# A change to a kernel

A Trainium2 kernel in raw Bass. Each change is traced through the code before it is run; then its result is given, and at the end why.

## The inputs

From the reference program:

~~~python
D_MODEL = 1024
BATCH = 1
SEQ = 1024
DEPTH = 1
MEM_LEN = 256
HEAD_DIM = 64
EPS = 1e-6
N_LRU_HEADS = 6
D_LRU = N_LRU_HEADS * HEAD_DIM
CONV_WIDTH = 4
LRU_C = 8.0
N_SWA_HEADS = 6
N_SWA_KV = 2
SWA_GROUP = N_SWA_HEADS // N_SWA_KV
D_SWA = N_SWA_HEADS * HEAD_DIM
D_SWA_KV = N_SWA_KV * HEAD_DIM
WINDOW = 128
BLOCK = 128
N_MEM_HEADS = 4
D_MEM = N_MEM_HEADS * HEAD_DIM
D_MIX = D_LRU + D_SWA + D_MEM
D_IN = 2 * D_LRU + D_SWA + 2 * D_SWA_KV + D_MEM
N_EXPERTS = 32
TOP_K = 4
D_FF = D_MODEL
SWIGLU_ALPHA = 1.702
SWIGLU_LIMIT = 7.0
MOE_BLOCK = 128
kernel_name = "hymba_style_rglru_swa_sink_mem_moe"
_drawn_inputs = setup_inputs
def setup_inputs(seed: int = 0) -> dict:
    key = jax.random.key(seed)
    ks = jax.random.split(key, 32)
    f32 = jnp.float32
    L = DEPTH
    def nrm(k, shape, scale):
        return jax.random.normal(k, shape, f32) * scale
    def gain(k, shape):
        return 1.0 + 0.05 * jax.random.normal(k, shape, f32)
    u = jax.random.uniform(ks[8], (L, D_LRU), f32, 0.9, 0.999)
    a0 = u ** (1.0 / LRU_C)
    lam = jnp.log(a0) - jnp.log1p(-a0)
    return {
        "x": jax.random.normal(ks[0], (BATCH, SEQ, D_MODEL), f32),
        "mem": jax.random.normal(ks[1], (BATCH, MEM_LEN, D_MODEL), f32),
        "g_mix": gain(ks[2], (L, D_MODEL)),
        "w_in": nrm(ks[3], (L, D_MODEL, D_IN), D_MODEL ** -0.5),
        "conv_w": nrm(ks[4], (L, CONV_WIDTH, D_LRU), CONV_WIDTH ** -0.5),
        "conv_b": nrm(ks[5], (L, D_LRU), 0.02),
        "lru_wa": nrm(ks[6], (L, N_LRU_HEADS, HEAD_DIM, HEAD_DIM), HEAD_DIM ** -0.5),
        "lru_ba": nrm(ks[7], (L, D_LRU), 0.02),
        "lru_wx": nrm(ks[9], (L, N_LRU_HEADS, HEAD_DIM, HEAD_DIM), HEAD_DIM ** -0.5),
        "lru_bx": nrm(ks[10], (L, D_LRU), 0.02),
        "lru_lambda": lam,
        "q_norm_swa": gain(ks[11], (L, HEAD_DIM)),
        "k_norm_swa": gain(ks[12], (L, HEAD_DIM)),
        "swa_sinks": nrm(ks[13], (L, N_SWA_HEADS), 0.5),
        "g_mem": gain(ks[14], (L, D_MODEL)),
        "w_mem_kv": nrm(ks[15], (L, D_MODEL, 2 * D_MEM), D_MODEL ** -0.5),
        "q_norm_mem": gain(ks[16], (L, HEAD_DIM)),
        "k_norm_mem": gain(ks[17], (L, HEAD_DIM)),
        "g_out_lru": gain(ks[18], (L, D_LRU)),
        "g_out_swa": gain(ks[19], (L, D_SWA)),
        "g_out_mem": gain(ks[20], (L, D_MEM)),
        "w_out": nrm(ks[21], (L, D_MIX, D_MODEL), D_MIX ** -0.5),
        "g_ffn": gain(ks[22], (L, D_MODEL)),
        "w_router": nrm(ks[23], (L, D_MODEL, N_EXPERTS), D_MODEL ** -0.5),
        "b_router": nrm(ks[24], (L, N_EXPERTS), 0.01),
        "w1": nrm(ks[25], (L, N_EXPERTS, D_MODEL, 2 * D_FF), D_MODEL ** -0.5),
        "b1": nrm(ks[26], (L, N_EXPERTS, 2 * D_FF), 0.02),
        "w2": nrm(ks[27], (L, N_EXPERTS, D_FF, D_MODEL), D_FF ** -0.5),
        "b2": nrm(ks[28], (L, N_EXPERTS, D_MODEL), 0.02),
    }
def setup_inputs(seed=0):
    import zlib
    import numpy as np
    out = dict(_drawn_inputs(seed))
    spreads = {}
    factors = {'lru_ba': 6.807, 'lru_bx': 3.945, 'swa_sinks': 6.046, 'b1': 6.773, 'b2': 7.801}
    for name, (base, spread) in spreads.items():
        noise = np.random.default_rng([zlib.crc32(name.encode()), seed]).standard_normal(out[name].shape)
        drawn = base * np.exp(spread * noise) if base else spread * noise
        out[name] = __import__('jax').numpy.asarray(drawn.astype(out[name].dtype))
    for name, factor in factors.items():
        out[name] = (out[name] * factor).astype(out[name].dtype)
    return out
~~~

## The kernel

This version passes the check below. Parts that the changes do not touch are left out, as marked.

~~~python
from contextlib import ExitStack
import concourse.bass as bass
from concourse import mybir
F32 = mybir.dt.float32
F32R = mybir.dt.float32r
F16 = mybir.dt.float16
BF16 = mybir.dt.bfloat16
I32 = mybir.dt.int32
U32 = mybir.dt.uint32
ALU = mybir.AluOpType
ACT = mybir.ActivationFunctionType
AX_X = mybir.AxisListType.X
P = 128
D = 1024
S = 1024
NT = S // P
KD = D // P
MEM = 256
DH = 64
# ... lines 20 to 23 left out
E = 32
TOPK = 4
FF = 1024
HALF = 512
EPS = 1e-6
LIMIT = 7.0
ALPHA = 1.702
PASS = 2 * P
MAXPART = S // PASS
NPASS = 50
XW = D + E
SLOT = 2048
NSLOT = 12
# ... lines 37 to 43 stand in the diff
C_GMIX, C_GMEM, C_CONVW, C_CONVB, C_BA, C_BX, C_LAM, C_QS, C_KS, C_QM, C_KM, C_GOL, C_GOS, C_GOM = (
    0, 8, 16, 28, 31, 34, 37, 40, 41, 42, 43, 44, 47, 50)
NCOL = 52
# ... lines 47 to 50 left out
def hymba_layer(nc, x, mem, g_mix, w_in, conv_w, conv_b, lru_wa, lru_ba, lru_wx, lru_bx, lru_lambda,
# ... lines 52 to 54 left out
    with ExitStack() as ctx:
        def sb(name, shape, dt=F32):
            return ctx.enter_context(nc.sbuf_tensor(name, shape, dt))
        def sem(name):
# ... lines 59 to 62 left out
        ident = sb("ident", [P, P])
# ... lines 64 to 77 left out
        TE, TPART, TTWO, TDBL, TALL = 0, P, 2 * P, 3 * P, 4 * P
# ... lines 79 to 82 left out
        idx_cur = sb("idx_cur", [P, 2], I32)
        no_index = sb("no_index", [P, 2], I32)
        pad = sb("pad", [P, 2])
        gate_cur = sb("gate_cur", [P, 2])
# ... lines 87 to 90 left out
        uT = sb_early("uT", [P, NCT, S])
# ... lines 92 to 131 left out
        xrT = [uT[:, 9 + i, :].rearrange("p (k t) -> p k t", k=KD) for i in range(2)]
        lg, ex, mask, tmpe = (sqtmp[:, 1, i * NT * E:(i + 1) * NT * E].rearrange("p (t e) -> p t e", t=NT)
                              for i in range(4))
        gates, posm = (a[:, :, :].rearrange("p a b -> p (a b)")[:, 0:NT * E].rearrange("p (t e) -> p t e", t=NT)
                       for a in (km, vm))
        gatesT, b2_sb = uT[:, 11, :], uT[:, 12, :]
        b1_raw = uT[0:2 * E, 0:2, :].rearrange("p a b -> p (a b)")
        early.close()
        w_hi = [sb(f"w_hi{i}", [P, 4, HALF], F32R) for i in range(SPLIT)]
        w_lo = [sb(f"w_lo{i}", [P, 4, HALF], F32R) for i in range(SPLIT)]
# ... lines 142 to 157 stand in the diff
        x_in = [sem(f"x_in{i}") for i in range(2)]
        wA_in = [sem(f"wA_in{i}") for i in range(2)]
        wB_in = [sem(f"wB_in{i}") for i in range(3)]
        xrow_out = [sem(f"xrow_out{i}") for i in range(2)]
        gates_out, init_out = sem("gates_out"), sem("init_out")
        pool_const = sem("pool_const")
        dve_const = sem("dve_const")
        pool_step, dve_step = sem("pool_step"), sem("dve_step")
        sq_sum = sem("sq_sum")
        ms_ready = sem("ms_ready")
        rt_ready = sem("rt_ready")
        scaled = sem("scaled")
        tr_done, tr_out = sem("tr_done"), sem("tr_out")
        mkv_done, mkv_out = sem("mkv_done"), sem("mkv_out")
        in_done, in_out = sem("in_done"), sem("in_out")
        conv_done = sem("conv_done")
        gate_mm, gate_act = sem("gate_mm"), sem("gate_act")
        ab_ready, frac_ready, root_ready = sem("ab_ready"), sem("frac_ready"), sem("root_ready")
        gelu_done, ylru, lru_sq, lru_ss = sem("gelu_done"), sem("ylru"), sem("lru_sq"), sem("lru_ss")
        nsq, nss, nroot, normed = sem("nsq"), sem("nss"), sem("nroot"), sem("normed")
        sc_done, sc_out, nmx_ready, exp_done, sink_in, sink_exp = map(
            sem, "sc_done sc_out nmx_ready exp_done sink_in sink_exp".split())
        pt_done, pt_act, pt_dve, pv_done, o_ready, o_ss, yt_done, yt_out = map(
            sem, "pt_done pt_act pt_dve pv_done o_ready o_ss yt_done yt_out".split())
        grp_ms, grp_root, grp_rs = sem("grp_ms"), sem("grp_root"), sem("grp_rs")
        op_done, op_out, h_sq, h_ms, h_root, xr_ready = map(
            sem, "op_done op_out h_sq h_ms h_root xr_ready".split())
        xt_done, xt_out, lg_done, lg_out = map(sem, "xt_done xt_out lg_done lg_out".split())
        ex_in, ex_done, mask_ready, pos_done, gates_ready, gt_done, gt_out, init_mm, init_ready = map(
            sem, "ex_in ex_done mask_ready pos_done gates_ready gt_done gt_out init_mm init_ready".split())
        ptab_ready, ttab_ps, ttab_ready = sem("ptab_ready"), sem("ttab_ps"), sem("ttab_ready")
        slot_in = [sem(f"slot_in{i}") for i in range(RAW)]
# ... lines 190 to 203 stand in the diff
        zeroed, moe_step = sem("zeroed"), sem("moe_step")
        units = [(h, c) for h in range(2) for c in range(6)]
        units += [(h, c) for c in (K, V) for h in range(2)] + [(h, c) for c in (Q, Q + 1, Q + 2, QM, QM + 1) for h in range(2)]
        upos = {u: i for i, u in enumerate(units)}
        normt = [(uT[:, K, :], S, C_KS), (km[:, :, :].rearrange("p a b -> p (a b)"), 2 * MEM, C_KM)]
        normt += [(uT[:, Q + i, :], S, C_QS) for i in range(3)] + [(uT[:, QM + i, :], S, C_QM) for i in range(2)]
        norm_units = [(h, n) for h in range(2) for n, (_, w, _) in enumerate(normt) if h < w // HALF]
# ... lines 211 to 217 left out
            scb.append(scb[-1] + len(score_banks(kind)))
            hc.append(hc[-1] + heads(kind))
            ytc.append(ytc[-1] + heads(kind) // 2)
# ... lines 221 to 236 stand in the diff
            (C_GMIX, g_mix, KD), (C_GMEM, g_mem, KD), (C_CONVB, conv_b, LT), (C_BA, lru_ba, LT), (C_BX, lru_bx, LT),
            (C_LAM, lru_lambda, LT), (C_GOL, g_out_lru, LT), (C_GOS, g_out_swa, LT), (C_GOM, g_out_mem, 2))]
        vector_rows += [(C_CONVW, 12, 0, P, conv_w[0].rearrange("w (k p) -> (w k) p", p=P))]
# ... lines 240 to 247 left out
        def _(sp):
# ... lines 249 to 269 left out
            def load_slot(e, s):
# ... lines 271 to 275 left out
                sp.dma_start(dst, src.rearrange("o p k c -> (o p) k c")).then_inc(slot_in[s % RAW], 16)
            sp.wait_ge(ylru, 2 * LT)
            sp.dma_start(gbc, g_ffn.to_broadcast([P, D])).then_inc(gbc_in, 16)
# ... lines 279 to 286 left out
            for half in range(2):
                sp.dma_start(b1_raw[half * E:(half + 1) * E, :], b1[0]).then_inc(b1_in, 16)
# ... lines 289 to 296 left out
            with sp.Fori(0, total) as p:
                e_now = sp.value_load(ttab[0:1, bass.ds(p + TE, 1)], min_val=0, max_val=E - 1)
                e_next = sp.value_load(ttab[0:1, bass.ds(p + (TE + 1), 1)], min_val=0, max_val=E - 1)
                for s in range(RAW, RAW + NSLOT):
                    sp.wait_ge(raw_done[s % RAW], p * (NSLOT // RAW) + s // RAW)
                    load_slot(e_now if s < NSLOT else e_next, s % NSLOT)
        @block.gpsimd
        def _(po):
            po.memset(ident[:, :], 0.0).then_inc(pool_step, 1)
# ... lines 306 to 334 left out
            po.dma_start(b_rt[:, :], b_router.to_broadcast([P, E])).then_inc(rt_in, 16)
            po.dma_start(sinkb[:, :], swa_sinks.to_broadcast([P, NQ])).then_inc(rt_in, 16)
# ... lines 337 to 357 left out
            for i in range(NT):
                po.wait_ge(xr_ready, i + 1)
                po.dma_start(xrows[i * P:(i + 1) * P, 0:D], xrow[i % 2]).then_inc(xrow_out[i % 2], 16)
# ... lines 361 to 363 left out
            po.wait_ge(xt_done, 2 * NT)
            po.memset(gatesT, 0.0).then_inc(padded, 1)
            po.memset(b2_sb, 0.0).then_inc(padded, 1)
# ... lines 367 to 372 stand in the diff
            none_reg, last_row = po.alloc_register("none"), po.alloc_register("last_row")
            po.reg_mov(none_reg, 0)
            def by_index(idx, g):
                return bass.IndirectOffsetOnAxis(ap=idx[:, g:g + 1], axis=0)
            def gather_x():
                po.wait_ge(zeroed, 2)
                for g in range(2):
                    po.reg_add(last_row, none_reg, S - 1)
                    po.indirect_dma_start(out=xg[:, g, :], out_offset=None, in_=xrows[:, :],
                                          in_offset=by_index(idx_next, g),
                                          bounds_check=last_row, oob_is_err=False).then_inc(xg_in, 16)
# ... lines 384 to 392 stand in the diff
                dbl = po.value_load(ttab[0:1, bass.ds(p + TDBL, 1)], min_val=0, max_val=NPASS)
                before = (p, dbl)
                def body(groups):
                    po.tensor_tensor(idx_cur[:, :], idx_next[:, :], no_index[:, :], ALU.add).then_inc(idxcur_ready, 1)
                    po.wait_ge(idx_ready, p + 2)
                    for g in groups:
                        po.wait_ge(xgt_done[g], before[g] + 1)
                    po.wait_ge(gate_copied, p + 1)
# ... lines 401 to 416 stand in the diff
                    body((0, 1))
                with po.Else():
                    body((0,))
            po.wait_ge(xg_in, total * 32 + 32)
        @block.scalar
        def _(act_e):
# ... lines 423 to 443 left out
            for u in range(4):
                act_e.wait_ge(mkv_done, u + 1)
                dst = km[:, u, :] if u < 2 else vm[:, u - 2, :]
                act_e.activation(dst, ps[:, u, 0:MEM], ACT.Copy).then_inc(mkv_out, 1)
            def take_unit(i):
# ... lines 449 to 452 left out
                act_e.activation(uT[:, c, h * HALF:(h + 1) * HALF], ps[:, i % 4, :], ACT.Copy).then_inc(in_out, 1)
            def lru_gates(c):
# ... lines 455 to 462 left out
                act_e.activation(lru_tmp[:, 3, :], lru_tmp[:, 1, :], ACT.Tanh, scale=col(C_SP8 + c)).then_inc(ab_ready, 1)
                act_e.activation(lru_tmp[:, 4, :], lru_tmp[:, 1, :], ACT.Exp, scale=col(C_NSP8 + c)).then_inc(ab_ready, 1)
# ... lines 465 to 485 left out
            for h in range(2):
                act_e.wait_ge(nss, len(normt))
                act_e.activation(rroot[0:NH, h * HALF:(h + 1) * HALF], ps[0:NH, 4 + h, :],
                                 ACT.Sqrt, bias=col(C_EPS)[0:NH], scale=1.0 / DH).then_inc(nroot, 1)
# ... lines 490 to 502 left out
            def take_probs(j):
                kind, b = items[j]
                for k in range(0, heads(kind) // 2, 2):
# ... lines 506 to 508 left out
                    act_e.activation(probsT[:, 4 * k:4 * k + 4, :], ps[:, 4, :].rearrange("p (a b) -> p a b", a=4),
                                     ACT.Copy).then_inc(pt_act, 1)
# ... lines 511 to 529 left out
            for i in range(NT):
# ... lines 531 to 536 left out
                for m in range(2):
                    act_e.wait_ge(xt_done, 2 * i + m + 1)
                    if i >= 2:
                        act_e.wait_ge(lg_done, i - 1)
                    act_e.activation(xrT[i % 2][:, 4 * m:4 * m + 4, :],
                                     ps[:, 6, :].rearrange("p (a b) -> p a b", a=4), ACT.Copy).then_inc(xt_out, 1)
            act_e.wait_ge(ex_in, 1)
            act_e.activation(ex[:, :, :], ex[:, :, :], ACT.Exp).then_inc(ex_done, 1)
            for i in range(2):
                act_e.wait_ge(gt_done, 4 * i + 4)
                act_e.wait_ge(padded, 2)
# ... lines 548 to 555 stand in the diff
            act_e.wait_ge(w_used, SPLIT)
            act_e.preload_act_table(ACT.Gelu_apprx_sigmoid)
            for s in range(LEAD):
                act_e.wait_ge(slot_in[s], 16)
# ... lines 560 to 566 stand in the diff
            total = act_e.value_load(ttab[0:1, TALL:TALL + 1], min_val=1, max_val=NPASS)
            with act_e.Fori(0, total) as p:
                two = act_e.value_load(ttab[0:1, bass.ds(p + TTWO, 1)], min_val=0, max_val=1)
                dbl = act_e.value_load(ttab[0:1, bass.ds(p + TDBL, 1)], min_val=0, max_val=NPASS)
                p12 = act_e.snap(p * NSLOT)
# ... lines 572 to 590 stand in the diff
                            act_e.wait_ge(at_done[g], pieces[g] + (j + 1))
# ... lines 592 to 612 stand in the diff
                    body((0,))
        @block.tensor
        def _(pe):
            pe.wait_ge(pool_const, 1)
            pe.wait_ge(vec_in, 16 * NVEC)
            pe.transpose(ps[:, 0, 0:NCOL], vrow[:, :], ident[0:NCOL, 0:NCOL]).then_inc(vec_ps, 1)
# ... lines 619 to 703 left out
            for u, (h, n) in enumerate(norm_units):
# ... lines 705 to 707 left out
                pe.matmul(ps[:, 4 + u % 4, :], headrow[:, 2 * n:2 * n + 2, :].rearrange("p a b -> p (a b)"),
                          rroot[:, h * HALF:(h + 1) * HALF], start=True, stop=True).then_inc(spread, 1)
# ... lines 710 to 727 left out
            def transpose_probs(j):
                kind, b = items[j]
                for k in range(heads(kind) // 2):
# ... lines 731 to 736 left out
                    for a in range(4):
                        h, part = 2 * k + a // 2, a % 2
# ... lines 739 to 787 left out
            def project(i):
                kk = 0
# ... lines 790 to 799 left out
            def route(i):
# ... lines 801 to 813 left out
                m.then_inc(lg_done, 1)
# ... lines 815 to 819 left out
            def token_ids(n, bank):
                pe.wait_ge(onehot_ready, n)
# ... lines 822 to 840 left out
            for i in range(NT):
                pe.transpose(ps[0:E, i // 4, (i % 4) * P:(i % 4 + 1) * P], gates[:, i, :], ident[:, :]).then_inc(gt_done, 1)
# ... lines 843 to 857 left out
            def three(acc, hi, lo, whi, wlo, first, last):
                pe.matmul(acc, hi, whi, start=first, stop=False)
                pe.matmul(acc, hi, wlo, start=False, stop=False)
                return pe.matmul(acc, lo, whi, start=False, stop=last)
            pe.wait_ge(idx_ready, 1)
            pe.wait_ge(xg_in, 32)
            transpose_x(0, 4)
            total = pe.value_load(ttab[0:1, TALL:TALL + 1], min_val=1, max_val=NPASS)
            with pe.Fori(0, total) as p:
                two = pe.value_load(ttab[0:1, bass.ds(p + TTWO, 1)], min_val=0, max_val=1)
                dbl = pe.value_load(ttab[0:1, bass.ds(p + TDBL, 1)], min_val=0, max_val=NPASS)
                uses = pe.snap(p * (NSLOT // RAW))
                p32 = pe.snap(p * 32)
                pieces = (pe.snap(p * 4), pe.snap(dbl * 4))
# ... lines 872 to 883 stand in the diff
                            if j:
                                pe.wait_ge(alo_ready[g], pieces[g] + j)
                            elif g:
                                pe.wait_ge(idx_ready, p + 2)
                            for a in range(2):
                                m = pe.transpose(ps[:, 7 - g, a * P:(a + 1) * P],
                                                 act[:, g, j % 2, a * P:(a + 1) * P], ident[:, :])
                            m.then_inc(at_done[g], 1)
                    def up(s, g):
                        j, kh = s // 2, s % 2
                        wait_words(s)
                        if kh == 0:
                            if j == 0:
                                pe.wait_ge(combined[g], halves[g] + 1)
                            pe.wait_ge(h_free[g], pieces[g] + (j + 1))
                            if j == 0:
                                pe.wait_ge(xlo_ready[g], nth[g] + 1)
                        acc = ps[:, 2 * (j % 2) + g, :]
                        if kh == 1:
                            if j == 0:
                                pe.wait_ge(b1_lo, 1)
                                pe.wait_ge(sel_ready, p + 1)
# ... lines 906 to 939 stand in the diff
                        transpose_x(1, 6)
                        up(1, 0)
                        up(0, 1)
# ... lines 943 to 950 left out
                        if s in (4, 6):
                            transpose_act((s - 4) // 2)
                    pe.wait_ge(xg_in, p32 + 64)
# ... lines 954 to 965 stand in the diff
                    body((0,))
        @block.vector
        def _(dve):
            chain = [0]
            def link(ins):
                chain[0] += 1
                ins.then_inc(dve_step, 1)
                dve.wait_ge(dve_step, chain[0])
# ... lines 974 to 981 left out
            for n, (a, b) in enumerate(((0, 2), (2, 6), (6, 10))):
                dve.wait_ge(sq_sum, b)
                dve.tensor_scalar(st[:, 16 + a:16 + b], st[:, a:b], 1.0 / D, EPS, ALU.mult, ALU.add).then_inc(ms_ready, 1)
# ... lines 985 to 1021 left out
            for c in range(LT):
# ... lines 1023 to 1036 left out
                dve.scalar_tensor_tensor(out=t, in0=w, scalar=1.0, in1=t, op0=ALU.add, op1=ALU.mult).then_inc(frac_ready, 1)
# ... lines 1038 to 1044 left out
                dve.tensor_tensor_scan(u, lru_tmp[:, 4, :], ix, 0.0, ALU.mult, ALU.add).then_inc(ylru, 1)
# ... lines 1046 to 1049 left out
            for h in range(2):
                dve.reciprocal(rroot[0:NH, h * HALF:(h + 1) * HALF],
                               rroot[0:NH, h * HALF:(h + 1) * HALF]).then_inc(rroot_ready, 1)
# ... lines 1053 to 1067 left out
            scale = DH ** -0.5
# ... lines 1069 to 1154 left out
            dve.tensor_scalar(grp[:, 16:24], sso[:, 1, :], 1.0 / (NM * DH), EPS, ALU.mult, ALU.add).then_inc(grp_ms, 1)
            dve.wait_ge(grp_root, 1)
            link(dve.reciprocal(grp[:, 0:24], grp[:, 0:24]))
            def residual(i):
                for g in range(3):
                    for half in range(2):
# ... lines 1161 to 1165 left out
                        dve.scalar_tensor_tensor(out=hh, in0=ps[:, 2 * g + half, :], scalar=grp[:, 8 * g + i:8 * g + i + 1],
                                                 in1=hh, op0=ALU.mult, op1=ALU.add).then_inc(op_out, 1)
            def ffn_norm(i):
                dve.wait_ge(h_sq, i + 1)
                dve.tensor_scalar(st[:, 8 + i:9 + i], st[:, i:i + 1], 1.0 / D, EPS, ALU.mult, ALU.add).then_inc(h_ms, 1)
# ... lines 1171 to 1177 left out
            def take_logits(i):
                dve.wait_ge(lg_done, i + 1)
                dve.tensor_tensor(lg[:, i, :], ps[:, 7, 0:E], b_rt[:, :], ALU.add).then_inc(lg_out, 1)
# ... lines 1181 to 1198 left out
            link(dve.tensor_tensor(mask[:, :, :], ie, idxf[:, :, 0:1].to_broadcast([P, NT, E]), ALU.is_equal))
            for k in range(1, TOPK):
                link(dve.tensor_tensor(tmpe[:, :, :], ie, idxf[:, :, k:k + 1].to_broadcast([P, NT, E]), ALU.is_equal))
                link(dve.tensor_tensor(mask[:, :, :], mask[:, :, :], tmpe[:, :, :], ALU.add))
# ... lines 1203 to 1205 left out
            link(dve.tensor_reduce(st[:, 0:NT], gates[:, :, :], AX_X, ALU.add))
            link(dve.reciprocal(st[:, 8:8 + NT], st[:, 0:NT]))
            dve.tensor_tensor(gates[:, :, :], gates[:, :, :],
                              st[:, 8:8 + NT].rearrange("p (t a) -> p t a", a=1).to_broadcast([P, NT, E]),
                              ALU.mult).then_inc(gates_ready, 1)
# ... lines 1211 to 1217 stand in the diff
                link(dve.scalar_tensor_tensor(out=npass[:, :], in0=cnt[:, :], scalar=float(j * PASS), in1=npass[:, :],
                                              op0=ALU.is_gt, op1=ALU.add))
            link(dve.tensor_scalar(npass[:, 0:1], npass[:, 0:1], 1.0, None, ALU.max))
            link(dve.tensor_tensor_scan(cum[:, :], npass[:, :], npass[:, :], 0.0, ALU.add, ALU.max))
            link(dve.tensor_scalar(tmpe[:, 0, :], cum[:, :], iota_p[:, 0:1], None, ALU.is_le))
            link(dve.tensor_tensor(tmpe[:, 1, :], tmpe[:, 0, :], cum[:, :], ALU.mult))
            link(dve.tensor_reduce(st[:, 16:17], tmpe[:, 0, :], AX_X, ALU.add))
# ... lines 1225 to 1228 left out
            link(dve.tensor_scalar(tmpe[:, 2, :], iota_e[:, :], ptab[:, 0:1], None, ALU.is_equal))
            link(dve.tensor_tensor(tmpe[:, 2, :], tmpe[:, 2, :], cnt[:, :], ALU.mult))
            link(dve.tensor_reduce(st[:, 19:20], tmpe[:, 2, :], AX_X, ALU.add))
            link(dve.scalar_tensor_tensor(out=st[:, 20:21], in0=ptab[:, 1:2], scalar=float(-PASS), in1=st[:, 19:20],
                                          op0=ALU.mult, op1=ALU.add))
# ... lines 1234 to 1236 left out
            flags, upto = dblrow[:, 0:P], dblrow[:, P:2 * P]
            link(dve.tensor_copy(flags, ps[0:1, 4, 2 * P:3 * P]))
            link(dve.tensor_tensor_scan(upto, flags, flags, 0.0, ALU.add, ALU.max))
# ... lines 1240 to 1253 stand in the diff
                dve.wait_ge(moe_step, n)
                dve.scalar_tensor_tensor(out=idx_next[:, :], in0=ps[:, bank, 0:2], scalar=-1.0, in1=pad[:, :],
                                         op0=ALU.add, op1=ALU.add).then_inc(idx_ready, 1)
            def minus_hi(lo, x, hi):
                return dve.tensor_tensor(lo, x, hi.bitcast(F32), ALU.subtract)
            def take_xlo(n, g, bank):
                dve.wait_ge(xhi_ready[g], n)
                minus_hi(xT_lo[g][:, :, :], ps[:, bank:bank + 2, :].rearrange("p m (a b) -> p (m a) b", a=4),
                         xT_hi[g][:, :, :]).then_inc(xlo_ready[g], 1)
            for g in range(2):
                dve.memset(credit[:, g:g + 1], 0.0).then_inc(h_free[g], 2)
                dve.memset(credit[:, 2 + g:3 + g], 0.0).then_inc(combined[g], 2)
            dve.memset(credit[:, 4:5], 0.0).then_inc(w_used, SPLIT)
            dve.wait_ge(xr_ready, NT)
# ... lines 1268 to 1273 stand in the diff
                hh = xh[:, i, half * HALF:(half + 1) * HALF]
                dve.tensor_tensor(hh, ps[:, 2 + u % 2, :], hh, ALU.add).then_inc(init_ready, 1)
            for s in range(LEAD):
                dve.wait_ge(hi_ready, s + 1)
                minus_hi(w_lo[s][:, :, :], slot(s), w_hi[s][:, :, :]).then_inc(raw_done[s], 1)
            take_xlo(1, 0, 4)
            dve.wait_ge(b1_hi, 1)
            minus_hi(b1w[E:2 * E, :], b1_raw[E:2 * E, :], b1w[E:2 * E, :]).then_inc(b1_lo, 1)
            dve.wait_ge(b1_lo, 1)
            dve.wait_ge(init_out, 16 * NT)
            with dve.Fori(0, total) as p:
                e = dve.value_load(ttab[0:1, bass.ds(p + TE, 1)], min_val=0, max_val=E - 1)
                two = dve.value_load(ttab[0:1, bass.ds(p + TTWO, 1)], min_val=0, max_val=1)
# ... lines 1287 to 1370 stand in the diff
                    body((0,))
            for i in range(RAW):
                dve.wait_ge(slot_in[i], total * 32 + 16)
# ... lines 1374 to 1392 left out
~~~

## The check

Each version is built for the chip and then run in the instruction-level simulator with its race detector on. The run must end, and the outputs must be finite and agree with the reference within bounds. A version can fail by a data race, a semaphore race, a deadlock, NaN or inf, wrong values, a read of memory that it has not written, or a refusal by the build. The simulator fills memory that was never written with NaN and refuses most reads of bytes that still belong to an earlier tile.

## Change 1, to the kernel above

~~~diff
--- before.py
+++ after.py
@@ -37,7 +37,6 @@
 RAW = 6
 SPLIT = 4
 LEAD = 3
-WHOLE = (5, 7)
 AHEAD_OOB = 1 << 20
 LRU, GATE, Q, K, V, QM = 0, 3, 6, 9, 10, 11
 NCT = 13
@@ -142,16 +141,16 @@
         xg = sb("xg", [P, 2, XW])
         onehot = sb("onehot", [P, NT, PASS], F16)
         iota_s = sb("iota_s", [P, S + PASS], F16)
-        place = sb("place", [P, NT, E], F16)
         xT_hi, xT_lo = ([sb(f"{n}0", [P, KD, P], F32R)] for n in ("xT_hi", "xT_lo"))
-        xT_f = sb("xT_f", [P, KD // 2, P])
         b1w = sb("b1w", [2 * E, 2 * FF], F32R)
+        limit = sb("limit", [P, HALF // 2, 2])
         for n, tiles in (("xT_hi", xT_hi), ("xT_lo", xT_lo)):
             tiles.append(sb(f"{n}1", [P, KD, P], F32R))
         actT_hi, actT_lo = ([sb(f"{n}{g}", [P, KD, P], F32R) for g in range(2)] for n in ("actT_hi", "actT_lo"))
         sel = sb("sel", [2 * E, P], F32R)
-        glu, lin, gel, act = (sb(n, [P, 2, 2, HALF // 2]) for n in ("glu", "lin", "gel", "act"))
-        rows = sb("rows", [P, 2, D])
+        hm = sb("hm", [P, 2, 2, HALF])
+        gel, act = (sb(n, [P, 2, 2, HALF // 2]) for n in ("gel", "act"))
+        y = sb("y", [P, 2, D])
         ps = ctx.enter_context(nc.psum_tensor("ps", [P, 8, HALF], F32))
         mem_in, w_mem_in, vec_in, rt_in, wout_in, kz_in, b2_in, gbc_in = map(
             sem, "mem_in w_mem_in vec_in rt_in wout_in kz_in b2_in gbc_in".split())
@@ -190,14 +189,14 @@
         hi_ready = sem("hi_ready")
         raw_done = [sem(f"raw_done{i}") for i in range(RAW)]
         w_used, y_half = sem("w_used"), sem("y_half")
-        b1_in, b1_hi, b1_lo, sel_ready = map(sem, "b1_in b1_hi b1_lo sel_ready".split())
+        b1_in, b1_plus, b1_hi, b1_lo, sel_ready = map(sem, "b1_in b1_plus b1_hi b1_lo sel_ready".split())
         onehot_ready, ids_done, idx_ready, idxcur_ready, gate_copied = map(
             sem, "onehot_ready ids_done idx_ready idxcur_ready gate_copied".split())
         xg_in = sem("xg_in")
-        (rows_in, scattered, h_free, glu_ready, gel_ready, act_ready, at_done,
+        (scattered, h_free, gel_ready, act_ready, at_done,
          ahi_ready, alo_ready, combined, xgt_done, xhi_ready, xlo_ready) = (
             [sem(f"{n}{g}") for g in range(2)] for n in
-            ("rows_in scattered h_free glu_ready gel_ready act_ready at_done "
+            ("scattered h_free gel_ready act_ready at_done "
              "ahi_ready alo_ready combined xgt_done xhi_ready xlo_ready").split())
         vec_ps, vec_ready, lam_in, lam_exp, gw_in, rroot_ready, spread, lru_gained, kz_zero, padded = map(
             sem, "vec_ps vec_ready lam_in lam_exp gw_in rroot_ready spread lru_gained kz_zero padded".split())
@@ -221,16 +220,12 @@
         ptac = [0]
         for kind, _ in items:
             ptac.append(ptac[-1] + (heads(kind) // 2 + 1) // 2)
-        def whole_of(groups):
-            return WHOLE if len(groups) == 1 else ()
         def next_x_bank(groups):
             return 5 if len(groups) == 1 else 4
         def ids_bank(groups):
             return 3 if len(groups) == 1 else 6
         def y_bank(groups, g, b):
             return 4 * b + g if len(groups) == 2 else 1 + 3 * b
-        def counted(s, whole):
-            return 2 if s - 1 in whole else 1
         def slot(s):
             return ring[:, (s % RAW) * SLOT:(s % RAW + 1) * SLOT].rearrange("p (k c) -> p k c", k=4)
         vector_rows = [(base, k, 0, P, v[0].rearrange("(k p) -> k p", p=P)) for base, v, k in (
@@ -367,6 +362,8 @@
             po.memset(xg[:, :, :], 0.0).then_inc(zeroed, 1)
             po.iota(iota_s[:, :], [[1, S + PASS]], base=0, channel_multiplier=0,
                     allow_small_or_imprecise_dtypes=True).then_inc(zeroed, 1)
+            po.memset(limit[:, :, 0], LIMIT).then_inc(zeroed, 1)
+            po.memset(limit[:, :, 1], LIMIT + 1.0).then_inc(zeroed, 1)
             po.wait_ge(gates_ready, 1)
             po.dma_start(xrows.rearrange("(t p) c -> p t c", p=P)[:, :, D:XW], gates[:, :, :]).then_inc(gates_out, 16)
             po.wait_ge(gates_out, 16)
@@ -384,9 +381,8 @@
             po.wait_ge(idx_ready, 1)
             gather_x()
             po.wait_ge(init_out, 16 * NT)
-            po.memset(rows[:, :, :], 0.0).then_inc(zeroed, 1)
             po.memset(no_index[:, :], 0).then_inc(zeroed, 1)
-            po.wait_ge(zeroed, 4)
+            po.wait_ge(zeroed, 5)
             total = po.value_load(ttab[0:1, TALL:TALL + 1], min_val=1, max_val=NPASS)
             with po.Fori(0, total) as p:
                 two = po.value_load(ttab[0:1, bass.ds(p + TTWO, 1)], min_val=0, max_val=1)
@@ -401,16 +397,11 @@
                     gather_x()
                     po.wait_ge(idxcur_ready, p + 1)
                     for g in groups:
-                        po.reg_add(last_row, none_reg, S - 1)
-                        po.indirect_dma_start(out=rows[:, g, :], out_offset=None, in_=out[0],
-                                              in_offset=by_index(idx_cur, g),
-                                              bounds_check=last_row, oob_is_err=False).then_inc(rows_in[g], 16)
-                    for g in groups:
                         po.wait_ge(combined[g], before[g] * 2 + 4)
                         po.reg_add(last_row, none_reg, S - 1)
-                        po.indirect_dma_start(out=out[0], out_offset=by_index(idx_cur, g), in_=rows[:, g, :],
-                                              in_offset=None, bounds_check=last_row,
-                                              oob_is_err=False).then_inc(scattered[g], 16)
+                        po.indirect_dma_start(out=out[0], out_offset=by_index(idx_cur, g), in_=y[:, g, :],
+                                              in_offset=None, bounds_check=last_row, oob_is_err=False,
+                                              compute_op=ALU.add).then_inc(scattered[g], 16)
                     for g in groups:
                         po.wait_ge(scattered[g], before[g] * 16 + 16)
                 with po.If(two > 0):
@@ -548,8 +539,6 @@
                 act_e.activation(gatesT[0:E, i * HALF:(i + 1) * HALF], ps[0:E, i, :], ACT.Copy).then_inc(gt_out, 1)
             def take_xhi(n, g, bank):
                 act_e.wait_ge(xgt_done[g], n)
-                if g == 0:
-                    act_e.activation(xT_f[:, :, :], ps[:, bank + 1, :].rearrange("p (a b) -> p a b", a=4), ACT.Copy)
                 act_e.activation(xT_hi[g][:, :, :], ps[:, bank:bank + 2, :].rearrange("p m (a b) -> p (m a) b", a=4),
                                  ACT.Copy).then_inc(xhi_ready[g], 1)
             act_e.wait_ge(op_done, 6 * NT)
@@ -560,7 +549,7 @@
                 act_e.activation(w_hi[s][:, :, :], slot(s), ACT.Copy).then_inc(hi_ready, 1)
             act_e.wait_ge(ttab_ready, 1)
             take_xhi(1, 0, 4)
-            act_e.wait_ge(b1_in, 32)
+            act_e.wait_ge(b1_plus, 1)
             act_e.wait_ge(lg_done, NT)
             act_e.activation(b1w[:, :], b1_raw, ACT.Copy).then_inc(b1_hi, 1)
             act_e.wait_ge(init_out, 16 * NT)
@@ -572,19 +561,16 @@
                 p32 = act_e.snap(p * 32)
                 pieces = (act_e.snap(p * 4), act_e.snap(dbl * 4))
                 def body(groups):
-                    whole = whole_of(groups)
                     def split_hi(s):
-                        if s in whole:
-                            return
                         act_e.wait_ge(slot_in[s % RAW], p32 + 16 * (s // RAW + 1))
-                        act_e.wait_ge(w_used, p12 + (s + 1 - (SPLIT if s - SPLIT in whole else 0)))
-                        act_e.activation(w_hi[s % SPLIT][:, :, :], slot(s), ACT.Copy).then_inc(hi_ready, counted(s, whole))
+                        act_e.wait_ge(w_used, p12 + (s + 1))
+                        act_e.activation(w_hi[s % SPLIT][:, :, :], slot(s), ACT.Copy).then_inc(hi_ready, 1)
                     def gelu(j):
                         for g in groups:
-                            act_e.wait_ge(glu_ready[g], pieces[g] + (j + 1))
+                            act_e.wait_ge(h_free[g], pieces[g] + (j + 3))
                             if j >= 2:
                                 act_e.wait_ge(act_ready[g], pieces[g] + (j - 1))
-                            act_e.activation(gel[:, g, j % 2, :], glu[:, g, j % 2, :],
+                            act_e.activation(gel[:, g, j % 2, :], hm[:, g, j % 2, :].rearrange("p (n two) -> p two n", two=2)[:, 0, :],
                                              ACT.Gelu_apprx_sigmoid).then_inc(gel_ready[g], 1)
                     def take_ahi(j):
                         for g in groups:
@@ -592,21 +578,35 @@
                             act_e.activation(actT_hi[g][:, 2 * j:2 * j + 2, :],
                                              ps[:, 7 - g, 0:256].rearrange("p (a b) -> p a b", a=2),
                                              ACT.Copy).then_inc(ahi_ready[g], 1)
+                    def combine(b):
+                        if b == 0:
+                            act_e.wait_ge(idxcur_ready, p + 1)
+                            act_e.wait_ge(gate_copied, p + 1)
+                            act_e.wait_ge(y_half, p + 1)
+                        else:
+                            act_e.wait_ge(w_used, p12 + (SPLIT + 12))
+                        for g in groups:
+                            act_e.activation(y[:, g, b * HALF:(b + 1) * HALF], ps[:, y_bank(groups, g, b), :], ACT.Copy,
+                                             scale=gate_cur[:, g:g + 1]).then_inc(combined[g], 1)
                     split_hi(3)
                     if len(groups) == 2:
                         take_xhi(dbl + 1, 1, 6)
                     split_hi(4)
                     for j in range(4):
+                        gelu(j)
                         split_hi(2 * j + 5)
-                        gelu(j)
-                        if j == 3:
+                        if j == 3 and len(groups) == 2:
                             take_xhi(p + 2, 0, next_x_bank(groups))
                         if j:
                             take_ahi(j - 1)
                         split_hi(2 * j + 6)
                     take_ahi(3)
+                    if len(groups) == 1:
+                        take_xhi(p + 2, 0, next_x_bank(groups))
                     split_hi(13)
                     split_hi(14)
+                    combine(0)
+                    combine(1)
                 with act_e.If(two > 0):
                     body((0, 1))
                 with act_e.Else():
@@ -872,12 +872,8 @@
                 halves = (pe.snap(p * 2), pe.snap(dbl * 2))
                 nth = (p, dbl)
                 def body(groups):
-                    whole = whole_of(groups)
                     def wait_words(s):
-                        if s in whole:
-                            pe.wait_ge(slot_in[s % RAW], p32 + 16 * (s // RAW + 1))
-                        else:
-                            pe.wait_ge(raw_done[s % RAW], uses + (s // RAW + 1))
+                        pe.wait_ge(raw_done[s % RAW], uses + (s // RAW + 1))
                     def transpose_act(j):
                         for g in groups:
                             pe.wait_ge(act_ready[g], pieces[g] + (j + 1))
@@ -906,34 +902,27 @@
                             pe.matmul(acc, sel[:, :], b1w[:, j * HALF:(j + 1) * HALF], start=False, stop=False)
                         for k in range(4):
                             kk = 4 * kh + k
-                            if s in whole:
-                                m = pe.matmul(acc, xT_f[:, k, :], slot(s)[:, k, :], start=kk == 0, stop=kk == KD - 1)
-                            else:
-                                m = three(acc, xT_hi[g][:, kk, :], xT_lo[g][:, kk, :],
-                                          w_hi[s % SPLIT][:, k, :], w_lo[s % SPLIT][:, k, :], kk == 0, kk == KD - 1)
+                            m = three(acc, xT_hi[g][:, kk, :], xT_lo[g][:, kk, :],
+                                      w_hi[s % SPLIT][:, k, :], w_lo[s % SPLIT][:, k, :], kk == 0, kk == KD - 1)
                         if g == groups[-1]:
-                            if s in whole:
-                                m.then_inc(raw_done[s % RAW], 1)
-                            else:
-                                m.then_inc(w_used, counted(s, whole))
-                    def down(s):
+                            m.then_inc(w_used, 1)
+                    def down(s, b):
                         j = s - 8
-                        wait_words(s)
-                        for b in range(2):
-                            if j == 0 and b == 1 and len(groups) == 2:
-                                pe.wait_ge(xlo_ready[0], p + 2)
-                            for g in groups:
-                                if j == 0 and b == 0 and len(groups) == 2:
+                        if b == 0:
+                            wait_words(s)
+                        for g in groups:
+                            if b == 0:
+                                pe.wait_ge(alo_ready[g], pieces[g] + (j + 1))
+                                if j == 0 and len(groups) == 2:
                                     pe.wait_ge(h_free[g], pieces[g] + 5)
-                                if b == 0:
-                                    pe.wait_ge(alo_ready[g], pieces[g] + (j + 1))
-                                for k in range(2):
-                                    m = three(ps[:, y_bank(groups, g, b), :], actT_hi[g][:, 2 * j + k, :],
-                                              actT_lo[g][:, 2 * j + k, :], w_hi[s % SPLIT][:, 2 * k + b, :],
-                                              w_lo[s % SPLIT][:, 2 * k + b, :], j == 0 and k == 0, j == 3 and k == 1)
-                            if j == 3 and b == 0:
-                                m.then_inc(y_half, 1)
-                        m.then_inc(w_used, counted(s, whole))
+                            for k in range(2):
+                                m = three(ps[:, y_bank(groups, g, b), :], actT_hi[g][:, 2 * j + k, :],
+                                          actT_lo[g][:, 2 * j + k, :], w_hi[s % SPLIT][:, 2 * k + b, :],
+                                          w_lo[s % SPLIT][:, 2 * k + b, :], j == 0 and k == 0, j == 3 and k == 1)
+                        if b:
+                            m.then_inc(w_used, 1)
+                        elif j == 3:
+                            m.then_inc(y_half, 1)
                     up(0, 0)
                     pe.wait_ge(idx_ready, p + 1)
                     if len(groups) == 2:
@@ -954,12 +943,22 @@
                     for g in range(2):
                         pe.wait_ge(combined[g], halves[g] + 2)
                     transpose_x(0, next_x_bank(groups))
-                    down(8)
-                    transpose_act(2)
-                    down(9)
+                    down(8, 0)
+                    if len(groups) == 2:
+                        down(9, 0)
+                        transpose_act(2)
+                        pe.wait_ge(xlo_ready[0], p + 2)
+                        down(8, 1)
+                        down(9, 1)
+                    else:
+                        down(8, 1)
+                        transpose_act(2)
+                        down(9, 0)
+                        down(9, 1)
                     transpose_act(3)
-                    down(10)
-                    down(11)
+                    for s in (10, 11):
+                        down(s, 0)
+                        down(s, 1)
                 with pe.If(two > 0):
                     body((0, 1))
                 with pe.Else():
@@ -1211,7 +1210,7 @@
             dve.wait_ge(pos_done, 1)
             link(dve.scalar_tensor_tensor(out=posm[:, :, :], in0=ps[:, 2, 0:NT * E].rearrange("p (t e) -> p t e", t=NT),
                                           scalar=1.0, in1=mask[:, :, :], op0=ALU.add, op1=ALU.mult))
-            link(dve.tensor_scalar(place[:, :, :], posm[:, :, :], -1.0, None, ALU.add))
+            link(dve.tensor_scalar(posm[:, :, :], posm[:, :, :], -1.0, None, ALU.add))
             link(dve.tensor_copy(cnt[:, :], ps[:, 3, 0:E]))
             link(dve.tensor_scalar(npass[:, :], cnt[:, :], 0.0, None, ALU.is_gt))
             for j in range(1, MAXPART):
@@ -1240,14 +1239,15 @@
             link(dve.tensor_tensor(ttab[0:1, TDBL:TDBL + P], upto, flags, ALU.subtract))
             dve.tensor_copy(ttab[0:1, 0:3 * P], ps[0:1, 4, 0:3 * P]).then_inc(ttab_ready, 1)
             dve.wait_ge(ttab_ready, 1)
-            dve.wait_ge(zeroed, 2)
+            dve.wait_ge(zeroed, 4)
             total = dve.value_load(ttab[0:1, TALL:TALL + 1], min_val=1, max_val=NPASS)
             def make_onehot(n):
                 e = dve.value_load(ttab[0:1, bass.ds(n + TE, 1)], min_val=0, max_val=E - 1)
                 part = dve.value_load(ttab[0:1, bass.ds(n + TPART, 1)], min_val=0, max_val=MAXPART)
-                dve.tensor_tensor(onehot[:, :, :],
-                                  iota_s[:, bass.ds(part * PASS, PASS)].rearrange("p (a s) -> p a s", a=1).to_broadcast([P, NT, PASS]),
-                                  place[:, :, bass.ds(e, 1)].to_broadcast([P, NT, PASS]), ALU.is_equal).then_inc(onehot_ready, 1)
+                slots = iota_s[:, bass.ds(part * PASS, PASS)]
+                for i in range(NT):
+                    m = dve.tensor_scalar(onehot[:, i, :], slots, posm[:, i, bass.ds(e, 1)], None, ALU.is_equal)
+                m.then_inc(onehot_ready, 1)
             def make_idx(n, bank):
                 dve.wait_ge(ids_done, n)
                 dve.tensor_scalar(pad[:, :], ps[:, bank, 0:2], 0.0, float(AHEAD_OOB), ALU.is_equal, ALU.mult).then_inc(moe_step, 1)
@@ -1268,6 +1268,9 @@
             make_onehot(0)
             make_idx(1, 6)
             make_onehot(1)
+            dve.wait_ge(b1_in, 32)
+            odd = b1_raw.rearrange("p (n two) -> p two n", two=2)[:, 1, :]
+            dve.tensor_scalar(odd, odd, 1.0, None, ALU.add).then_inc(b1_plus, 1)
             for u in range(2 * NT):
                 i, half = u // 2, u % 2
                 dve.wait_ge(init_mm, u + 1)
@@ -1287,84 +1290,71 @@
                 dbl = dve.value_load(ttab[0:1, bass.ds(p + TDBL, 1)], min_val=0, max_val=NPASS)
                 p12 = dve.snap(p * NSLOT)
                 pieces = (dve.snap(p * 4), dve.snap(dbl * 4))
-                rows16 = (dve.snap(p * 16 + 16), dve.snap(dbl * 16 + 16))
                 used = dve.snap(p * NSLOT + SPLIT)
-                uses = dve.snap(p * (NSLOT // RAW))
-                dve.wait_ge(combined[0], p * 2 + 2)
-                dve.wait_ge(combined[1], dbl * 2 + 2)
-                dve.tensor_tensor(sel[:, :], ident[0:2 * E, bass.ds(e, 1)].to_broadcast([2 * E, P]),
-                                  ident[0:2 * E, bass.ds(e + E, 1)].to_broadcast([2 * E, P]), ALU.add).then_inc(sel_ready, 1)
-                dve.wait_ge(xg_in, p * 32 + 32)
-                dve.tensor_copy(gate_cur[:, :].rearrange("p (g a) -> p g a", a=1),
-                                xg[:, :, bass.ds(e + D, 1)]).then_inc(gate_copied, 1)
                 def body(groups):
-                    whole = whole_of(groups)
                     def split_lo(s):
-                        if s in whole:
-                            return
                         dve.wait_ge(hi_ready, p12 + (s + 1))
                         minus_hi(w_lo[s % SPLIT][:, :, :], slot(s), w_hi[s % SPLIT][:, :, :]).then_inc(raw_done[s % RAW], 1)
                     def clamp(j):
-                        if 2 * j + 1 in whole:
-                            dve.wait_ge(raw_done[(2 * j + 1) % RAW], uses + ((2 * j + 1) // RAW + 1))
-                        else:
-                            dve.wait_ge(w_used, used + (2 * j + 2))
+                        dve.wait_ge(w_used, used + (2 * j + 2))
                         for g in groups:
                             n = pieces[g]
                             if j >= 2:
                                 dve.wait_ge(act_ready[g], n + (j - 1))
-                            pair = ps[:, 2 * (j % 2) + g, :].rearrange("p (n two) -> p two n", two=2)
-                            dve.tensor_scalar(glu[:, g, j % 2, :], pair[:, 0, :], LIMIT, None, ALU.min).then_inc(glu_ready[g], 1)
-                            dve.tensor_scalar(lin[:, g, j % 2, :], pair[:, 1, :], LIMIT, -LIMIT, ALU.min,
-                                              ALU.max).then_inc(h_free[g], 1)
+                            dve.tensor_tensor(hm[:, g, j % 2, :], ps[:, 2 * (j % 2) + g, :],
+                                              limit[:, :, :].rearrange("p n two -> p (n two)"), ALU.min).then_inc(h_free[g], 1)
                     def times_gelu(j):
                         for g in groups:
                             dve.wait_ge(gel_ready[g], pieces[g] + (j + 1))
                             dve.wait_ge(h_free[g], pieces[g] + (j + 3))
                             if j >= 2:
                                 dve.wait_ge(at_done[g], pieces[g] + (j - 1))
-                            dve.scalar_tensor_tensor(out=act[:, g, j % 2, :], in0=lin[:, g, j % 2, :], scalar=1.0,
-                                                     in1=gel[:, g, j % 2, :], op0=ALU.add, op1=ALU.mult).then_inc(act_ready[g], 1)
+                            dve.scalar_tensor_tensor(out=act[:, g, j % 2, :], scalar=1.0 - LIMIT, op0=ALU.max,
+                                                     in0=hm[:, g, j % 2, :].rearrange("p (n two) -> p two n", two=2)[:, 1, :],
+                                                     in1=gel[:, g, j % 2, :], op1=ALU.mult).then_inc(act_ready[g], 1)
                     def take_alo(j):
                         for g in groups:
                             dve.wait_ge(ahi_ready[g], pieces[g] + (j + 1))
                             minus_hi(actT_lo[g][:, 2 * j:2 * j + 2, :],
                                      ps[:, 7 - g, 0:256].rearrange("p (a b) -> p a b", a=2),
                                      actT_hi[g][:, 2 * j:2 * j + 2, :]).then_inc(alo_ready[g], 1)
-                    def combine(b):
-                        if b == 0:
-                            dve.wait_ge(y_half, p + 1)
-                        else:
-                            dve.wait_ge(w_used, used + 12)
-                        for g in groups:
-                            if b == 0:
-                                dve.wait_ge(rows_in[g], rows16[g])
-                            rb = rows[:, g, b * HALF:(b + 1) * HALF]
-                            dve.scalar_tensor_tensor(out=rb, in0=ps[:, y_bank(groups, g, b), :], scalar=gate_cur[:, g:g + 1], in1=rb,
-                                                     op0=ALU.mult, op1=ALU.add).then_inc(combined[g], 1)
+                    def select_expert():
+                        dve.tensor_tensor(sel[:, :], ident[0:2 * E, bass.ds(e, 1)].to_broadcast([2 * E, P]),
+                                          ident[0:2 * E, bass.ds(e + E, 1)].to_broadcast([2 * E, P]), ALU.add).then_inc(sel_ready, 1)
+                    def take_gates():
+                        dve.wait_ge(combined[0], p * 2 + 2)
+                        dve.wait_ge(combined[1], dbl * 2 + 2)
+                        dve.wait_ge(xg_in, p * 32 + 32)
+                        dve.tensor_copy(gate_cur[:, :].rearrange("p (g a) -> p g a", a=1),
+                                        xg[:, :, bass.ds(e + D, 1)]).then_inc(gate_copied, 1)
+                    select_expert()
                     split_lo(3)
                     if len(groups) == 2:
                         take_xlo(dbl + 1, 1, 6)
+                    take_gates()
                     split_lo(4)
                     for j in range(4):
                         clamp(j)
                         if j == 0:
                             dve.wait_ge(idxcur_ready, p + 1)
                             make_idx(p + 2, ids_bank(groups))
-                        split_lo(2 * j + 5)
+                        if j < 3:
+                            split_lo(2 * j + 5)
+                        times_gelu(j)
                         if j == 3:
-                            take_xlo(p + 2, 0, next_x_bank(groups))
-                        times_gelu(j)
+                            if len(groups) == 2:
+                                take_xlo(p + 2, 0, next_x_bank(groups))
+                            split_lo(11)
                         if j:
                             take_alo(j - 1)
                         split_lo(2 * j + 6)
                         if j == 1:
                             make_onehot(p + 2)
                     take_alo(3)
+                    if len(groups) == 1:
+                        take_xlo(p + 2, 0, next_x_bank(groups))
                     split_lo(13)
-                    combine(0)
                     split_lo(14)
-                    combine(1)
                 with dve.If(two > 0):
                     body((0, 1))
                 with dve.Else():
~~~

### Trace

1. The hunks in order:
- Constants: `WHOLE` is removed.
- Buffers: `place` (512 B), `xT_f` (2048 B), `glu`, `lin` and `rows` go. `limit` (2048 B), `hm` (8192 B) and `y` (8192 B) come in.
- Semaphores: `b1_plus` is new; `rows_in` and `glu_ready` are gone.
- Helpers: `whole_of` and `counted` are removed.
- Pool: two memsets of `limit`, and the `zeroed` counts change. The gather of `out` rows is replaced by an accumulating scatter from `y`.
- ACT: no `xT_f` copy, a wait on `b1_plus`, gelu moved ahead of `split_hi(2j+5)`, and `combine` now on ACT.
- PE: every slot goes through `three`, and `down` is split by half.
- DVE: `posm` serves directly for the one-hot, b1 odd columns get +1, the clamp is fused, and sel/gate setup moves into the body.

2. Space. `place` and `xT_f` free 2560 B. `glu` and `lin` were 4096 B each and `rows` 8192 B, so 18944 B go. The additions are 2048 + 8192 + 8192 = 18432 B. The total shrinks by 512 B.

3. Does the fused clamp compute the same function? b1 odd columns gain 1, so the odd output is lin+1. `limit` holds 7 and 8, giving min(glu,7) and min(lin+1,8). Then `scalar=1.0 - LIMIT, op0=ALU.max` gives max(.,-6) times gelu. The old form was max(min(lin,7),-7)+1, which is identical. Both b1 copies are raised before `b1w` is copied, and `b1_lo` subtracts from the raised raw words. hi+lo therefore equals b1+1.

4. Operands. The clamp has one PSUM input and one SBUF input, which VectorE permits. `hm[:, g, j%2, :]` is 512 wide, as is the flattened `limit`. The de-interleaved views are 256 wide, matching `gel` and `act`. The ACT `combine` reads PSUM with a per-partition scale, a form the Trainium skill's ScalarE page describes. The one-hot compare uses an fp32 [P,1] scalar against fp16 iota. Positions below 1280 are integers, exact in fp16 up to 1024 (real positions reach 1023). Unrouted tokens hold -1 and match nothing.

5. `zeroed`: xg 1, iota 2, limit 3 and 4, no_index 5. DVE waits 4 before the loop, hence before the first clamp; Pool waits 5; `gather_x` waits 2. All counts agree.

6. `b1_plus`: DVE waits `b1_in` 32, adds, then increments, and ACT waits 1. SP issues the b1 loads before its printed expert loop. Their preceding waits are left out, but the loads stand before the left-out lines 289 to 296. No printed cycle arises: ACT reaches the wait after `take_xhi(1,0,4)`, while DVE's init loop needs only PE.

7. hm reuse. `gelu(j)` waits `h_free` ≥ pieces+j+3. With credit 2, `clamp(j)` brings it to exactly that. `clamp(2)` overwrites hm slot 0 after act_ready pieces+1, meaning `times_gelu(0)` has read hm and ACT's gelu(0) preceded it through `gel_ready`. Across passes, DVE has passed `gel_ready` for j=2 and 3 before the next clamp. PE's at_done chain closes DVE's own reads.

8. w_used. Credit 4; slot s used brings p12+4+s+1. `split_hi(11)` waits p12+12, so slots 0..7 are used. Removing the WHOLE special cases restores 12 increments per pass in both bodies. `hi_ready` also gains 12 per pass, and `combine(1)` waits p12+16, i.e. all twelve.

9. Deadlock, two groups.
- ACT, j=0: gelu(0) needs clamp(0), which needs slots 0 and 1 used and `split_lo(4)`. ACT issued `split_hi(4)` before, so it proceeds. `split_lo(5)` then needs `split_hi(5)`, whose slot 1 is used.
- j=2: clamp(2) needs slot 5, split at j=0. `times_gelu(2)` needs `transpose_act(0)`, issued after up(4).
- j=3: clamp(3) needs slot 7, split at j=1. gelu(3), `split_hi(11)` and `take_xhi(p+2)` need PE's transpose_x, which waits xg_in p32+64. Pool issues that once idx_ready p+2, xgt_done and gate_copied arrive, all earlier on DVE and PE.
- down(8,0) and down(9,0) need raw 8 and 9 and alo 1 and 2, all issued before j=3. `transpose_act(2)` needs act_ready 3. `xlo_ready[0]` p+2 follows times_gelu(3), which of PE's act transposes needs only at_done 2.
- `transpose_act(3)` needs alo 3, after `split_lo(11)`, whose hi is already issued. No cycle.

10. Deadlock, one group. down(8) and down(9) complete before `take_xhi(p+2,0,5)`, and PE does not wait for xlo there. `take_ahi(3)` needs `transpose_act(3)`, which follows down(9,1). `split_hi(12)` needs slot 8, already used. This closes.

11. PSUM banks. Two groups: y in 0,1 and 4,5; x transposes in 4,5 (group 0) and 6,7 (group 1). down(8,1) writes banks 4 and 5 after xlo p+2, and down(8,0) writes 0,1 after `h_free` pieces+5, which is clamp(2). `combine(0)` reads 0,1 after y_half while PE writes only 4,5. Next pass, up(0,0) waits combined 2p+1 (the first half), and transpose_x(0) waits the second half for both groups. One group: y in 1 and 4, x in 5,6, act in 7. A following two-group pass writes 6,7 only after up(0,0) has seen xlo_ready. A following up(0,1) on bank 1 sits behind the combined[0] wait of up(0,0).

12. gate_cur and sel. `take_gates` waits combined of the earlier passes, so ACT's reads are over. `combine` waits gate_copied p+1. `select_expert` dropped its combined wait. Is PE still reading sel? DVE passed w_used used+8 in clamp(3), after the last sel matmul.

13. y and the scatter. The old reading of `rows` is gone, and y is fully written for each group scattered. ACT overwrites y after idxcur_ready p+1, which Pool posts after waiting `scattered` of the previous pass. Combined reaches 2n+4, as Pool waits. The Trainium skill's DMA page warns that accumulates to the same bytes need a wait. Within a pass the two groups hold different tokens of one expert; between passes Pool waits. Padding indices exceed the bound and are dropped. Initial `out` is complete through init_out.

14. `posm` now lives through the loop, in `vm` storage, and `limit` is written by Pool soon after `xt_done`. Could either share bytes with an early tile? The allocations of `vm` and of the early tiles other than `uT` are left out. By offsets, `limit` sits inside the bytes the old `b1w` held, yet ACT waits `lg_done` NT before `b1w` while the `limit` memsets show no such wait. This stays the open risk; no printed line decides it.

15. Weighing: arithmetic, counts, bank order and slot order all close. The riskiest new access closed by a line is the accumulating scatter from `y`, held by `po.wait_ge(scattered[g], before[g] * 16 + 16)` ahead of the next `idxcur_ready`. The remaining doubt is an overlay race on `limit` or `posm`. A pass is forecast.

Verdict before the run: it passes the check (chance of passing: 66 in 100).

### Result

The version failed with a data race.

~~~text
RaceCondition: Single-core race (core 0)
READ(uT) without proper synchronization with prior op WRITE(limit) which is Pool instruction #55, but this READ is only synchronized with Pool instructions through #42.
Prior Instruction I-321 :  PL Memset out=[dt.float32@limit_set:[[512, 128], [2, 256]]] mode=Const constant=1088421888  update:S[zeroed]++1
Current Instruction I-2834 :  PE Matmult wait:S[lg_out]>=7 out=[dt.float32@ps_set+3584:[[4096, 128], [1, 32]]] in=[dt.float32@w_rt_set:[[256, 128], [1, 32]], dt.float32@uT_set+10240:[[13312, 128], [1, 128]]] start_tensor_calc=True stop_tensor_calc=False tile_size=(128, 128) tile_position=(0, 0) 
~~~

## Trying a fix

Step 14 already found this fault. Pool's #55, constant 1088421888 (7.0), is the first `limit` memset, following only `xt_done`. PE's read at `uT_set+10240`, behind `lg_out` 7, is token tile 7's `xrT[1]`. The repair must hold both memsets behind `lg_done` NT; `gates_ready` implies it.

~~~diff
--- before.py
+++ after.py
@@ -363,7 +363,7 @@
             po.iota(iota_s[:, :], [[1, S + PASS]], base=0, channel_multiplier=0,
                     allow_small_or_imprecise_dtypes=True).then_inc(zeroed, 1)
+            po.wait_ge(gates_ready, 1)
             po.memset(limit[:, :, 0], LIMIT).then_inc(zeroed, 1)
             po.memset(limit[:, :, 1], LIMIT + 1.0).then_inc(zeroed, 1)
-            po.wait_ge(gates_ready, 1)
             po.dma_start(xrows.rearrange("(t p) c -> p t c", p=P)[:, :, D:XW], gates[:, :, :]).then_inc(gates_out, 16)
             po.wait_ge(gates_out, 16)
~~~

DVE posts `gates_ready` only after taking every logit tile, each behind `lg_done`, so all `xrT` reads precede both memsets. Pool already waited there, and DVE's wait for `zeroed` 4 comes after its post, so no cycle arises; counts and space stay. Hidden risks remain: `posm` now lives in `vm` bytes throughout the loop, where later tiles may lie, and the two accumulating scatters of a pass are unordered with each other. Chance of passing: 77 in 100.

The patched version passed the check.

The simulator reported no race in the patched version; it was not run on a chip. The patch cures the race with more order than needed: `gates_ready` also waits for DVE's gate arithmetic, so the `limit` memsets give up overlapping it. "following only `xt_done`" is false: `po.wait_ge(xr_ready, i + 1)` precedes too. Tile 7, and DVE taking every logit tile first, rest on left-out lines. The printed lines show no second place to mend.

## Why change 1 failed

The rule, from the message and the Trainium skill's overview: engines run in parallel, so a write over bytes that another engine still reads needs a wait for that reader. `xt_done` counts transposes into PSUM; it orders neither ACT's last copy into `xrT` nor PE's later read. Before the change the bytes belonged to `b1w`, whose writer on ACT waited with `act_e.wait_ge(lg_done, NT)`.

A chip would be exposed too: nothing orders the engines there either, and the logits could come out wrong (not run).

The trace in hindsight. Step 14 raised the right suspicion and then left it: "This stays the open risk; no printed line decides it". Its offsets were right. Past `iota_s`, the old `b1w` spanned bytes 10752 to 18944 and `limit` now takes 16384 to 18432. It also saw that ACT waits `lg_done` for NT before writing `b1w`. What it did not ask is what that wait protects. The source, `b1_raw`, is `uT[0:2 * E, 0:2, :]`, whose load had its own wait on `b1_in`, now on `b1_plus`, so the wait on `lg_done` points at destination bytes still holding `xrT`. Step 15 then weighed a missing wait as a mere doubt.

Step 4 also misstates fp16: integers are exact up to 2048, not 1024; its conclusion holds. Step 8 says that removing the `WHOLE` cases restores 12 increments per pass, but `counted` already made the old one-group body count 12; the waits it checks still hold. Step 9 names gelu(3) and `split_hi(11)` among the work that needs PE's `transpose_x`, but only `take_xhi(p + 2, 0, ...)` does: gelu(3) needs clamp(3), and `split_hi(11)` needs its loaded slot and slot 7 used. The `posm` storage it doubted is unchanged in the patched version, which ran clean.

To carry over. When a change puts a new buffer into reused memory, find which old buffer held those bytes and what wait its first writer took, then require the new first writer to be ordered after every earlier use of the bytes it takes. A count of transposes done does not cover the copy and the matmuls that follow them.
